# A change to a kernel

A Trainium2 kernel in raw Bass. Each change is traced through the code before it is run; then its result is given, and at the end why.

## The inputs

From the reference program:

~~~python
D_MODEL = 1024
BATCH = 1
SEQ = 256
DEPTH = 1
DEC_BATCH = 1
DEC_SEQ = 512
PAST_LEN = 128
GRID_W = 64
N_MEM = 256
ATT_HEADS = 8
ATT_KV_HEADS = 2
HEAD_DIM = 64
ATT_WIDTH = ATT_HEADS * HEAD_DIM
KV_WIDTH = ATT_KV_HEADS * HEAD_DIM
Q_BLOCK = 128
ROPE_THETA = 10000.0
ROPE_AXIS_DIM = HEAD_DIM // 2
CONV_WIDTH = D_MODEL - ATT_WIDTH
CONV_KSIZE = 31
MIX_WIDTH = ATT_WIDTH + CONV_WIDTH
IN_WIDTH = ATT_WIDTH + 2 * KV_WIDTH + 2 * CONV_WIDTH
MEM_HEADS = 4
MEM_HEAD_DIM = D_MODEL // MEM_HEADS
N_GROUPS = 4
EXPERTS_PER_GROUP = 8
N_EXPERTS = N_GROUPS * EXPERTS_PER_GROUP
TOP_K = 2
D_EXPERT = 256
LN_EPS = 1e-5
RMS_EPS = 1e-6
DEEPNORM_ALPHA = (2.0 * DEPTH) ** 0.25
DEEPNORM_BETA = (8.0 * DEPTH) ** -0.25
kernel_name = 'hybrid_bidir_encoder_gqa_conformer_hmoe'
~~~

The reference program's inputs, by name, type and shape:

~~~text
x_prompt: float32 [1, 256, 1024]
x_sample: float32 [1, 512, 1024]
mem_prompt: float32 [1, 256, 1024]
mem_sample: float32 [1, 256, 1024]
ln_in_g: float32 [1024]
ln_in_b: float32 [1024]
ln_mem_g: float32 [1024]
ln_mem_b: float32 [1024]
w_in: float32 [1, 1024, 1792]
q_norm_g: float32 [1, 64]
k_norm_g: float32 [1, 64]
conv_w: float32 [1, 31, 512]
conv_b: float32 [1, 512]
conv_ln_g: float32 [1, 512]
conv_ln_b: float32 [1, 512]
w_mix_out: float32 [1, 1024, 1024]
ln1_g: float32 [1, 1024]
ln1_b: float32 [1, 1024]
w_cq: float32 [1, 1024, 1024]
w_ck: float32 [1, 1024, 1024]
w_cv: float32 [1, 1024, 1024]
w_co: float32 [1, 1024, 1024]
ln2_g: float32 [1, 1024]
ln2_b: float32 [1, 1024]
w_router_g: float32 [1, 1024, 4]
b_router_g: float32 [1, 4]
w_router_e: float32 [1, 4, 1024, 8]
b_router_e: float32 [1, 4, 8]
w_e_gate: float32 [1, 32, 1024, 256]
w_e_up: float32 [1, 32, 1024, 256]
w_e_down: float32 [1, 32, 256, 1024]
ln3_g: float32 [1, 1024]
ln3_b: float32 [1, 1024]
~~~

## The kernel

This version passes the check below. Parts that the changes do not touch are left out, as marked.

~~~python
from contextlib import ExitStack
import concourse.bass as bass
from concourse import mybir
F32 = mybir.dt.float32
I32 = mybir.dt.int32
U32 = mybir.dt.uint32
ALU = mybir.AluOpType
ACT = mybir.ActivationFunctionType
AX = mybir.AxisListType
P = 128
D = 1024
KC = D // P
SEQS = ((0, 256), (256, 512))
T = sum(n for _, n in SEQS)
NT = T // P
# ... lines 16 to 19 left out
CONV, TAPS = 512, 31
# ... lines 21 to 25 left out
MHEADS, MHD = 4, 256
GROUPS, EPG = 4, 8
# ... lines 28 to 31 left out
ALPHA = 2.0 ** 0.25
C = P
BLOCKS = T // C
# ... lines 35 to 41 stand in the diff
def weight_slabs(w_in, w_mix, w_ck, w_cv, w_cq, w_co):
    return [("a", w_in[:, 768:1280]), ("g", w_in[:, 1280:1792]), ("q", w_in[:, 0:512]), ("kv", w_in[:, 512:768]),
            ("mix0", w_mix[:, 0:512]), ("mix1", w_mix[:, 512:1024]),
# ... lines 45 to 51 left out
        for pair in range(PAIRS):
# ... lines 53 to 83 left out
        for _ in range(2 if what == "P" else 1):
# ... lines 85 to 89 left out
EXPERT_BLOCKS, RANK_AT = expert_blocks()
NSB = len(EXPERT_BLOCKS)
# ... lines 92 to 97 stand in the diff
    down_at = {j: 4 * j + 7 for j in range(NSB)}
    late = [(gu_at[LAST_BLOCK[n - GU_SLOTS]], 0, n, "gu") for n in range(GU_SLOTS, NE)]
    late += [(down_at[LAST_BLOCK[n - D_SLOTS]], 1, n, "d") for n in range(D_SLOTS, NE)]
    return [(what, n) for _, _, n, what in sorted(late)]
# ... lines 102 to 128 left out
    for kind, units in (("s", SELF), ("x", CROSS)):
# ... lines 130 to 172 left out
def encoder(nc, x, mem, w_slabs, lnp, rope_cos, rope_sin, q_gain, k_gain, cpar_dram, w_router, b_router,
            w_gate, w_up, w_down, y):
# ... lines 175 to 181 stand in the diff
            return ctx.enter_context(nc.sbuf_tensor(name, shape, dt))
        def sem(name):
            return ctx.enter_context(nc.semaphore(name))
        ps = ctx.enter_context(nc.psum_tensor("ps", [P, 8, 512], F32))
        hres = sb("hres", [P, NT, D])
        hT = sb("hT", [P, KC * T])
        cat = sb("cat", [P, KC * T])
        early = sb("early", [P, 8192])
        scr = sb("scr", [P, 6144])
        ring = sb("ring", [P, 3, SLOT])
        gb = sb("gb", [P, 2, D])
# ... lines 193 to 221 left out
        mT = scr[:, 0:4096].rearrange("p (k t) -> p k t", k=KC)
        mgb = scr[:, 4096:6144].rearrange("p (a d) -> p a d", a=2)
        mrow = [memx[:, D * n:D * (n + 1)] for n in range(2)]
        acc = catv[:, CC:2 * CC, :]
        ringf = ring[:, :, :].rearrange("p n c -> p (n c)")
# ... lines 227 to 239 stand in the diff
        ones_c = sb("ones_c", [P, P])
        before = sb("before", [P, P])
        qtab = sb("qtab", [P, 4, 4, 32])
        ktab = sb("ktab", [P, 4, 4, 32])
        qkg = sb("qkg", [P, 2, HD])
        cpar_in = sb("cpar_in", [TAPS + 3, CONV])
        cpar = sb("cpar", [P, CC, TAPS + 3])
        epsv = sb("epsv", [P, 2])
        stats = sb("stats", [P, 2, 2, 6])
# ... lines 249 to 254 stand in the diff
        nmax = sb("nmax", [P, 4])
        rsum = sb("rsum", [P, 4])
        rinv = sb("rinv", [P, 4])
        wr = sb("wr", [P, KC, NR])
        br = sb("br", [P, NR])[:, :]
        tvals = sb("tvals", [P, NT, 2, 2], I32)
        slots = sb("slots", [P, 2, NT], U32)
        tabs = sb("tabs", [P, 4, 2 * NE], U32)
        tab = sb("tab", [P, BLOCKS * NE * 2 + 2], I32)
# ... lines 264 to 269 stand in the diff
                 "fixed": [qtab[:, :, :, :].rearrange("p a b c -> p (a b c)"), 0, 512],
                 "fixed2": [ktab[:, :, :, :].rearrange("p a b c -> p (a b c)"), 0, 512]}
        def rv(*shape, of="early"):
            n, area = 1, areas[of]
            for k in shape:
                n *= k
            a = area[0][:, area[1]:area[1] + n]
            area[1] += n
            assert area[1] <= area[2]
            if len(shape) == 2:
                return a.rearrange("p (a b) -> p a b", a=shape[0])
            if len(shape) == 3:
                return a.rearrange("p (a b c) -> p a b c", a=shape[0], b=shape[1])
            return a
# ... lines 284 to 295 left out
        gsum, pgrp, ev, den = (rv(NT, of="late") for _ in range(4))
        gex = rv(NT, GROUPS, of="late")
# ... lines 298 to 300 left out
        slotf, belowf = rv(NT, of="late"), rv(NT, of="late")
        cnt, keyc, rnk, capc, excess, blocksc, base = (rv(1, of="late") for _ in range(7))
        more = rv(BLOCKS, of="late")
        hitm = rv(BLOCKS, LIST, of="late")
# ... lines 305 to 311 stand in the diff
        ecol = rv(1, of="fixed")
        riotaD = rv(P, of="fixed")
        riota = [riotaD, rv(P, of="fixed2"), rv(P, of="fixed2")]
        jb = rv(BLOCKS, LIST, of="fixed2")
        bank_full = [sem(f"bank_full{b}") for b in range(8)]
        bank_free = [sem(f"bank_free{b}") for b in range(8)]
        first_in = sem("first_in")
        slab_in = [sem(f"slab_in{n}") for n in range(3)]
        x_in = [sem(f"x_in{n}") for n in range(NT)]
        mem_in = [sem(f"mem_in{n}") for n in range(2)]
        gb_in, mgb_in, conv_in, small_in, rope_in = sem("gb_in"), sem("mgb_in"), sem("conv_in"), sem("small_in"), sem("rope_in")
        const_pool, const_ready = sem("const_pool"), sem("const_ready")
        ln_stats, ln_coef, ln_hat, ln_gain, ln_done = (sem(n) for n in
                                                       ("ln_stats", "ln_coef", "ln_hat", "ln_gain", "ln_done"))
        dve_step, pool_step = sem("dve_step"), sem("pool_step")
        conv_done = [sem("conv_done_pool"), sem("conv_done_dve")]
        rqk_ready = sem("rqk_ready")
        u_ready, taps_ready = sem("u_ready"), sem("taps_ready")
        qkv_raw, rot_ready = sem("qkv_raw"), [sem("rot_pool"), sem("rot_dve")]
        tabs_ready = sem("tabs_ready")
        conv_sq, conv_norm, conv_out = sem("conv_sq"), sem("conv_norm"), sem("conv_out")
        max_ready, inv_ready, prob_ready = sem("max_ready"), sem("inv_ready"), sem("prob_ready")
        h2_stored, route_exp, route_const, route_dve = sem("h2_stored"), sem("route_exp"), sem("route_const"), sem("route_dve")
        table_init, slots_ready, table_done, tab_in = sem("table_init"), sem("slots_ready"), sem("table_done"), sem("tab_in")
        counts_in, ctl_ready = sem("counts_in"), sem("ctl_ready")
# ... lines 337 to 343 stand in the diff
            sem(n) for n in ("gu_full", "silu_done", "hid_ready", "down_full", "yo_a", "yo_d"))
# ... lines 345 to 353 stand in the diff
            eng.wait_ge(bank_full[b], n + 1)
            return ps[:, b, :]
        def was_read(eng, key):
            b, n = place[key]
            eng.wait_ge(bank_free[b], n + 1)
        def later(n):
            return not isinstance(n, int) or n >= 1
# ... lines 361 to 365 left out
                          f"cq{j}": ("cq", 4 * j + 3, 1), f"co{j}": ("co", NT - 1, j)}
        LN_X = list(range(NT))
# ... lines 368 to 375 stand in the diff
        def _(sp):
            def bcast(v):
                return v.rearrange("(a d) -> a d", a=1).to_broadcast([P, v.shape[0]])
            def load_gb(n):
                sp.dma_start(gb[:, 0, :], bcast(lnp[2 * n])).then_inc(gb_in, 16)
                sp.dma_start(gb[:, 1, :], bcast(lnp[2 * n + 1])).then_inc(gb_in, 16)
# ... lines 382 to 439 left out
            def load_gu(b, e):
                for off, w in ((0, w_gate), (2048, w_up)):
                    sp.dma_start(wgu[b][:, off:off + 2048],
                                 w[bass.ds(e, 1)].rearrange("e (p k) f -> p (e k f)", p=P)).then_inc(wgu_in[b], 16)
            def load_d(b, e):
                sp.dma_start(wd[b], w_down[bass.ds(e, 1)].rearrange("e (p k) f -> p (e k f)", p=P)).then_inc(wd_in[b], 16)
            def expert(n):
                if n < FIXED:
                    return n
                c = 1 + 2 * LIST + RANK_AT[n - FIXED]
                return sp.value_load(ctl[0:1, c:c + 1], min_val=0, max_val=NE - 1)
# ... lines 451 to 454 left out
            for i in range(NT):
                sp.wait_ge(ln_done, LN_2[i] + 1)
                sp.dma_start(h2_dram[i * P:(i + 1) * P, :], hres[:, i, :]).then_inc(h2_stored, 16)
            full(sp, ("co", NT - 1, 1))
            load_d(1, 1)
            load_gu(3, 3)
            load_d(2, 2)
# ... lines 462 to 470 stand in the diff
                    load_gu(n % GU_SLOTS, expert(n))
                else:
                    sp.wait_ge(down_full, LAST_BLOCK[n - D_SLOTS] + 1)
                    load_d(n % D_SLOTS, expert(n))
# ... lines 475 to 480 left out
            with sp.Fori(0, LIST // 2) as i:
                with sp.If(2 * i < n_over):
                    for b in range(2):
                        e = sp.value_load(ctl[0:1, bass.ds(1 + 2 * i + b, 1)], min_val=0, max_val=NE - 1)
# ... lines 485 to 510 stand in the diff
                pool.wait_ge(ln_done, n - 1)
            elif n >= 2:
                pool.wait_ge(ln_hat, shared(n - 2))
            link(nc.gpsimd.tensor_scalar(lnt[:, :], mv[:, n % 2, 1:2], LN_EPS, None, ALU.add))
            link(nc.gpsimd.tensor_tensor(lnc[:, n % 2, 0:1], lnt[:, :], mhalf[:, 0:1], ALU.pow))
            nc.gpsimd.tensor_scalar(lnc[:, n % 2, 1:2], mv[:, n % 2, 0:1], lnc[:, n % 2, 0:1], -1.0,
                                    ALU.mult, ALU.mult).then_inc(ln_coef, 1)
        def pool_gain(pool, n):
            if n in SHORT:
                return
            rows, g, _ = ln_rows(n)
            gb_wait(pool, n)
            pool.wait_ge(ln_hat, shared(n))
            nc.gpsimd.tensor_tensor(rows, rows, g, ALU.mult).then_inc(ln_gain, 1)
        def act_hat(act, n):
            if n in SHORT:
                return
            rows, _, _ = ln_rows(n)
            act.wait_ge(ln_coef, n + 1)
            nc.scalar.activation(rows, rows, ACT.Identity, bias=lnc[:, n % 2, 1:2],
                                 scale=lnc[:, n % 2, 0:1]).then_inc(ln_hat, 1)
        def dve_stats(dve, n, link):
            rows, _, _ = ln_rows(n)
            if n >= 2:
                dve.wait_ge(ln_coef, n - 1)
            for j in range(2):
                last = nc.vector.bn_stats(stats[:, n % 2, j, :], rows[:, 512 * j:512 * (j + 1)])
            link(last)
            nc.vector.bn_aggr(mv[:, n % 2, :], stats[:, n % 2, :, :]).then_inc(ln_stats, 1)
            if n in SHORT:
                dve.wait_ge(ln_stats, n + 1)
        def dve_bias(dve, n, link):
            rows, g, b = ln_rows(n)
            gb_wait(dve, n)
            if n in SHORT:
                link(nc.vector.scalar_tensor_tensor(out=rows, in0=rows, scalar=mv[:, n % 2, 0:1], in1=g,
                                                    op0=ALU.subtract, op1=ALU.mult))
                dve.wait_ge(ln_coef, n + 1)
                nc.vector.scalar_tensor_tensor(out=rows, in0=rows, scalar=lnc[:, n % 2, 0:1], in1=b,
                                               op0=ALU.mult, op1=ALU.add).then_inc(ln_done, 1)
                return
            dve.wait_ge(ln_gain, shared(n))
            nc.vector.tensor_tensor(rows, rows, b, ALU.add).then_inc(ln_done, 1)
# ... lines 554 to 582 left out
        def _(pool):
            steps = [0]
            def link(ins):
                steps[0] += 1
                ins.then_inc(pool_step, 1)
                pool.wait_ge(pool_step, steps[0])
            g = nc.gpsimd
            link(g.memset(mhalf[:, :], -0.5))
            g.memset(ones[:, :], 1.0).then_inc(const_pool, 1)
            g.memset(ident[:, :], 0.0).then_inc(const_pool, 1)
            g.memset(ones_c[:, :], 1.0 / CONV).then_inc(const_pool, 1)
            g.memset(epsv[:, :], LN_EPS).then_inc(const_pool, 1)
            pool.wait_ge(const_pool, 4)
            g.affine_select(out=ident[:, :], in_=ident[:, :], compare_op=ALU.not_equal, fill=1.0, base=0,
                            pattern=[[-1, P]], channel_multiplier=1).then_inc(const_pool, 1)
            g.affine_select(out=before[:, :], in_=ones[:, :], compare_op=ALU.is_gt, fill=0.0, base=0,
                            pattern=[[1, P]], channel_multiplier=-1).then_inc(const_pool, 1)
# ... lines 600 to 607 stand in the diff
                for k, n in enumerate(ns):
                    pool_coef(pool, n, link)
                    if k >= lag:
                        pool_gain(pool, ns[k - lag])
                for n in ns[len(ns) - lag:]:
                    pool_gain(pool, n)
# ... lines 614 to 619 left out
            pool.sem_inc(tabs_ready, 1)
# ... lines 621 to 647 left out
            def normalise(units, u0, paired):
                for u in range(len(units)):
# ... lines 650 to 652 left out
                    g.tensor_scalar(prob[u % 4][:, 0:width], prob[u % 4][:, 0:width], rinv[:, u % 4:u % 4 + 1],
                                    None, ALU.mult).then_inc(prob_ready, 1)
# ... lines 655 to 657 left out
            for a, st in ((desc, (-1, EPG, EPG)), (eiota, (1, NE, 0)), (thr, (C, BLOCKS, 0)),
                          (bcol, (NE, BLOCKS, -BLOCKS * NE)), (riota[1], (1, P, 0)), (riota[2], (1, P, P)),
                          (krow, (-1, NE, NE - 1))):
                g.iota(a, pattern=[[st[0], st[1]]], base=st[2], channel_multiplier=0,
                       allow_small_or_imprecise_dtypes=True).then_inc(route_const, 1)
            g.iota(riotaD.rearrange("p (h r) -> p h r", h=2), pattern=[[0, 2], [1, P // 2]], base=0, channel_multiplier=0,
                   allow_small_or_imprecise_dtypes=True).then_inc(route_const, 1)
            g.iota(jb, pattern=[[-1, BLOCKS], [1, LIST]], base=0, channel_multiplier=0,
                   allow_small_or_imprecise_dtypes=True).then_inc(route_const, 1)
            g.iota(ecol, pattern=[[0, 1]], base=0, channel_multiplier=1,
# ... lines 668 to 680 stand in the diff
            last_token, last_pair = pool.to_reg(T - 1), pool.to_reg(2 * T - 1)
            def row_index(j, k, dst, signal):
                kind, x, y = EXPERT_BLOCKS[j]
                if kind == "pair":
                    e, f = expert(x), expert(y)
                    g.tensor_tensor(dst[:, :], tabs[:, 0, bass.ds(NE * k + e, 1)], tabs[:, 1, bass.ds(NE * k + f, 1)],
                                    ALU.add).then_inc(signal, 1)
                else:
                    e = expert(x)
                    g.tensor_copy(dst[:, :], tabs[:, 2 + y, bass.ds(NE * k + e, 1)]).then_inc(signal, 1)
                pool.wait_ge(signal, j + 1)
                pool.sem_inc(index_seen, 1)
            def expert(n):
                if n < FIXED:
                    return n
                c = 1 + 2 * LIST + RANK_AT[n - FIXED]
                return pool.value_load(ctl[0:1, c:c + 1], min_val=0, max_val=NE - 1)
# ... lines 698 to 718 stand in the diff
            pool.wait_ge(tabs_done, 1)
            full(pool, ("co", NT - 1, 1))
            gather(0)
# ... lines 722 to 730 stand in the diff
                    pool.wait_ge(table_init, 16)
                    for k in range(2):
                        pool.wait_ge(slots_ready, k + 1)
                        for i in range(NT):
                            g.indirect_dma_start(table_dram, bass.IndirectOffsetOnAxis(ap=slots[:, k, i:i + 1], axis=0),
                                                 tvals[:, i, k, :], None, bounds_check=T * NE - 1,
                                                 oob_is_err=False).then_inc(table_done, 16)
# ... lines 738 to 745 stand in the diff
                    with pool.If(2 * i < n_over):
                        cs = [pool.value_load(ctl[0:1, bass.ds(1 + LIST + 2 * i + b, 1)], min_val=0,
                                              max_val=BLOCKS * NE) for b in range(2)]
                        for b in range(2):
                            pool.wait_ge(rowsT_full, NSB + 2 * i)
                            g.tensor_copy(gidx[b][:, :], col(cs[b])[0]).then_inc(gidx_ready, 1)
                            pool.wait_ge(gidx_ready, NSB + 2 * i + b + 1)
# ... lines 753 to 768 stand in the diff
            def transposed_out(key, dst, n=4):
                bank = full(act, key)
                a.activation(dst, bank[:, 0:n * P].rearrange("p (k t) -> p k t", k=n), ACT.Copy)
            act.wait_ge(const_ready, 1)
            def rows_T(layer, i):
                for j in range(2):
# ... lines 775 to 777 left out
                    a.activation(dst, bank.rearrange("p (k t) -> p k t", k=4), ACT.Copy).then_inc(free(key), 1)
# ... lines 779 to 795 left out
            def taps(c, k0, k1):
                length = SEQS[0][1]
                act.wait_ge(u_ready, c + 1)
                for k in range(k0, k1):
                    n = c * (TAPS - 1) + k - 1
                    src = upad[:, c, k:k + length]
                    if k == 0:
                        a.activation(acc[:, c, 0:length], src, ACT.Identity, bias=cpar[:, c, TAPS:TAPS + 1],
                                     scale=cpar[:, c, 0:1]).then_inc(taps_ready, 1)
# ... lines 805 to 823 left out
            for i in range(NT):
# ... lines 825 to 848 left out
                if i == CONV_AFTER["var"]:
                    for s, (t0, length) in enumerate(SEQS):
                        bank = full(act, ("var", s))
                        a.activation(cstd[:, t0:t0 + length], bank[:, 0:length], ACT.Sqrt,
                                     bias=epsv[:, 0:1]).then_inc(free(("var", s)), 1)
# ... lines 854 to 859 left out
            def exps(kind, units, u0):
# ... lines 861 to 869 left out
                for u, (n, s, h, i, width) in enumerate(units):
# ... lines 871 to 878 left out
                    a.activation(prob[u % 4][:, 0:width], ps[:, place[key][0], 0:width], ACT.Exp,
                                 bias=nmax[:, u % 4:u % 4 + 1],
# ... lines 881 to 889 left out
            def self_exps(k):
                act.wait_ge(max_ready, k + 1)
                for u in (2 * k, 2 * k + 1):
# ... lines 893 to 896 left out
                    a.activation(prob[u % 4][:, 0:width], ps[:, place[key][0], 0:width], ACT.Exp,
                                 bias=nmax[:, u % 4:u % 4 + 1],
# ... lines 899 to 927 left out
            for c in range(KC):
                for s, (t0, length) in enumerate(SEQS):
                    bank = full(act, ("cq", c, s))
                    a.activation(catv[:, c, t0:t0 + length], bank[:, 0:length], ACT.Copy,
                                 scale=MHD ** -0.5).then_inc(free(("cq", c, s)), 1)
# ... lines 933 to 939 left out
            for i in range(NT):
                was_read(act, ("hT", 2, i, 1))
                a.activation(hres[:, i, :], hres[:, i, :], ACT.Copy, scale=ALPHA).then_inc(scaled, 1)
            act.wait_ge(route_dve, 1)
            a.activation(gex, gex, ACT.Exp).then_inc(route_exp, 1)
            act.wait_ge(route_dve, 2)
            a.activation(ev, ev, ACT.Exp).then_inc(route_exp, 1)
            def block_act_T(j, b):
                act.wait_ge(rowsT_full, j + 1)
                a.activation(xT[b][:, 0:4, :], ps[:, 4, :].rearrange("p (k t) -> p k t", k=4),
                             ACT.Copy).then_inc(rowsT_a, 1)
            def block_act(j, b):
                act.wait_ge(gu_full, j + 1)
# ... lines 953 to 971 stand in the diff
                with act.If(2 * i < n_over):
# ... lines 973 to 981 stand in the diff
            steps = [0]
            def link(ins):
                steps[0] += 1
                ins.then_inc(dve_step, 1)
                dve.wait_ge(dve_step, steps[0])
# ... lines 987 to 1090 left out
            def residual(key, i, j):
                bank = full(dve, key)
                rows = hres[:, i, 512 * j:512 * (j + 1)]
# ... lines 1094 to 1117 left out
            dve_bias(dve, LN_2[-1], link)
            dve.wait_ge(small_in, 32)
            bank = full(dve, "route")
            v.tensor_tensor(lg, bank[:, 0:NT * NR].rearrange("p (t n) -> p t n", t=NT),
# ... lines 1122 to 1128 stand in the diff
                return a.rearrange("p (a e) -> p a e", a=1).to_broadcast([P, NT, n])
            def first_max(vals, n, top, mask, tmp, out):
                link(v.tensor_reduce(top, vals, AX.X, ALU.max))
# ... lines 1132 to 1137 left out
            v.tensor_tensor(gex, gl, over(gmx, GROUPS), ALU.subtract).then_inc(route_dve, 1)
# ... lines 1139 to 1144 left out
            v.tensor_tensor(ev, v2, v1, ALU.subtract).then_inc(route_dve, 1)
            v.tensor_tensor(e2, H1, H2, ALU.add).then_inc(route_dve, 1)
# ... lines 1147 to 1152 left out
            for i in range(NT):
                last = v.tensor_reduce(upto[:, i, :], both[:, 0:i + 1, :].rearrange("p t e -> p e t"), AX.X, ALU.add)
            last.then_inc(route_dve, 1)
            at_expert(pick[0], H1)
# ... lines 1157 to 1163 stand in the diff
            was_read(dve, "rank")
            def spread(m):
# ... lines 1166 to 1169 left out
            def tabled(m):
                first = full(dve, ("firstD", "firstA", "firstB")[m])
                if m == 0:
                    v.tensor_scalar(tabs[0:64, 0, :], first[0:64, 0:2 * NE], float(BIG), None, ALU.add)
                    v.tensor_scalar(tabs[64:P, 1, :], first[64:P, 0:2 * NE], float(BIG), None,
                                    ALU.add).then_inc(tabs_done, 1)
                    return
                v.tensor_scalar(tabs[:, 1 + m, :], first[:, 0:2 * NE], float(BIG), None, ALU.add).then_inc(tabs_done, 1)
# ... lines 1178 to 1194 left out
            link(v.tensor_reduce(capc[0:NE], atcap[0:NE], AX.X, ALU.add))
            v.tensor_scalar(capB[0:NE], ones[0:NE], capc[0:NE], None, ALU.mult).then_inc(ranked, 1)
            spread(1)
            bank = full(dve, "order")
# ... lines 1199 to 1204 stand in the diff
            v.tensor_copy(belowf, tokf).then_inc(scratch_done, 1)
            def late_slots():
# ... lines 1207 to 1210 left out
                for k in range(2):
                    link(v.tensor_tensor(rkp, ranks, pk[k], ALU.mult))
                    link(v.tensor_reduce(slotf, rkp, AX.X, ALU.add))
                    link(v.tensor_scalar(belowf, slotf, 0.0, 1.0e5, ALU.is_lt, ALU.mult))
                    link(v.tensor_tensor(slotf, slotf, belowf, ALU.add))
                    v.tensor_copy(slots[:, k, :], slotf).then_inc(slots_ready, 1)
                    dve.wait_ge(slots_ready, k + 1)
# ... lines 1218 to 1231 stand in the diff
                v.tensor_tensor(hitm[0:NE], hitm[0:NE],
                                more[0:NE].rearrange("p (b a) -> p b a", a=1).to_broadcast([NE, BLOCKS, LIST]),
                                ALU.mult).then_inc(counts_in, 1)
# ... lines 1235 to 1251 left out
            def block_dve_T(j, b):
                dve.wait_ge(rowsT_full, j + 1)
                v.tensor_copy(xT[b][:, 4:8, :], ps[:, 5, :].rearrange("p (k t) -> p k t", k=4)).then_inc(rowsT_d, 1)
            def block_dve_hT(j, b):
                dve.wait_ge(hidT_full, j + 1)
                v.tensor_copy(hidT[b], ps[:, 6, 0:2 * P].rearrange("p (k t) -> p k t", k=2)).then_inc(hidT_done, 1)
# ... lines 1258 to 1268 stand in the diff
                    block_dve_hT(m - 1, (m - 1) % 2)
                block_dve(m, m % 2)
# ... lines 1271 to 1285 stand in the diff
                with dve.If(2 * i < n_over):
                    for b in range(2):
# ... lines 1288 to 1312 stand in the diff
            def claim(key):
                b, n = place[key]
# ... lines 1315 to 1725 left out
~~~

## The check

Each version is built for the chip and then run in the instruction-level simulator with its race detector on. The run must end, and the outputs must be finite and agree with the reference within bounds. A version can fail by a data race, a semaphore race, a deadlock, NaN or inf, wrong values, a read of memory that it has not written, or a refusal by the build. The simulator fills memory that was never written with NaN and refuses most reads of bytes that still belong to an earlier tile.

## Change 1, to the kernel above

~~~diff
--- before.py
+++ after.py
@@ -35,7 +35,7 @@
 FIXED = 6
 RANK_CAP = (256,) * 2 + (128,) * 6 + (64,) * 24
 MIX = "BPMPMPMPBPMPMPMPP"
-GU_SLOTS, D_SLOTS = 6, 4
+GU_SLOTS, D_SLOTS = 7, 5
 LIST = 16
 BIG = 4095
 SLOT = KC * 512
@@ -92,6 +92,9 @@
 def experts_of(j):
     kind, a, b = EXPERT_BLOCKS[j]
     return (a, b) if kind == "pair" else (a,)
+SCATTERS = [0]
+for kind, _, _ in EXPERT_BLOCKS:
+    SCATTERS.append(SCATTERS[-1] + (2 if kind == "pair" else 1))
 LAST_BLOCK = {n: max(j for j in range(NSB) if n in experts_of(j)) for n in range(NE)}
 def load_order():
     gu_at = {j: 4 * j for j in range(NSB)}
@@ -175,7 +178,8 @@
     place, bank_uses = plan_banks()
     slab_names = [n for n, _ in w_slabs]
     h2_dram = nc.dram_tensor("h2_rows", [T, D], F32).ap()
-    pair_dram = nc.dram_tensor("pair_rows", [2 * T, D], F32).ap()
+    sum_dram = nc.dram_tensor("sum_rows", [T, D], F32).ap()
+    pw_dram = nc.dram_tensor("pair_weights", [2 * T, 1], F32).ap()
     table_dram = nc.dram_tensor("slot_table", [T * NE, 2], I32).ap()
     with ExitStack() as ctx:
         def sb(name, shape, dt=F32):
@@ -227,13 +231,16 @@
         wgu = [early[:, 0:4096], early[:, 4096:8192], scr[:, 0:4096], ringf[:, 0:4096], cat[:, 0:4096],
                ringf[:, 8192:12288]]
         wd = [scr[:, 4096:6144], ringf[:, 4096:6144], ringf[:, 6144:8192], cat[:, 4096:6144]]
+        hresf = hres[:, :, :].rearrange("p t d -> p (t d)")
+        wgu.append(hresf[:, 0:4096])
+        wd.append(hresf[:, 4096:6144])
         xg = [hT[:, D * n:D * (n + 1)] for n in range(2)]
         xT = [hT[:, D * (2 + n):D * (3 + n)].rearrange("p (k t) -> p k t", k=KC) for n in range(2)]
         yo = [hT[:, D * (4 + n):D * (5 + n)] for n in range(2)]
         act_g = [memx[:, 256 * n:256 * (n + 1)] for n in range(2)]
         hid = [memx[:, 512 + 256 * n:512 + 256 * (n + 1)] for n in range(2)]
         hidT = [memx[:, 1024 + 256 * n:1024 + 256 * (n + 1)].rearrange("p (k t) -> p k t", k=2) for n in range(2)]
-        prow = [(cat if n % 2 == 0 else scr)[:, D * (n // 2):D * (n // 2 + 1)] for n in range(2 * NT)]
+        frow = [cat[:, D * n:D * (n + 1)] for n in range(NT)]
         hot = [hT[:, 4096 + NT * P * n:4096 + NT * P * (n + 1)].rearrange("p (t r) -> p t r", t=NT) for n in range(2)]
         ident = sb("ident", [P, P])
         ones = sb("ones", [P, P])
@@ -249,6 +256,8 @@
         mv = sb("mv", [P, 2, 2])
         lnc = sb("lnc", [P, 2, 2])
         lnt = sb("lnt", [P, 1])
+        mv3 = sb("mv3", [P, NT, 2])
+        lnc3 = sb("lnc3", [P, NT, 3])
         ssq = sb("ssq", [P, NT, NQK])
         rqk = sb("rqk", [P, NT, 2, NQK])
         mhalf = sb("mhalf", [P, NQK])
@@ -264,6 +273,9 @@
         tinit = tab[:, 0:T * NE // P * 2]
         gidx = [sb(f"gidx{n}", [P, 1], U32) for n in range(2)]
         sidx = [sb(f"sidx{n}", [P, 1], U32) for n in range(2)]
+        widx = [sb(f"widx{n}", [P, 1], U32) for n in range(2)]
+        wcol = [sb(f"wcol{n}", [P, 1]) for n in range(2)]
+        other = sb("other", [P, 2], U32)
         ctl = sb("ctl", [1, 1 + 2 * LIST + NE], I32)
         pw = sb("pw", [P, 2, NT])
         areas = {"early": [ring[:, 2, :], 0, SLOT], "late": [gb[:, :, :].rearrange("p a d -> p (a d)"), 0, 2 * D],
@@ -305,7 +317,7 @@
         lst = rv(2 * BLOCKS * LIST, of="late")
         lstb = rv(BLOCKS * LIST, of="late")
         res = rv(1 + 2 * LIST, of="late")
-        tokf, pairf = rv(NT, of="fixed"), rv(NT, of="fixed")
+        tokf, pairf = rv(NT, of="fixed"), [rv(NT, of="fixed"), rv(NT, of="fixed")]
         desc, eiota = rv(EPG, of="fixed"), rv(NE, of="fixed")
         thr, bcol = rv(BLOCKS, of="fixed"), rv(BLOCKS, of="fixed")
         krow, kcol, caprank = rv(NE, of="fixed"), rv(1, of="fixed"), rv(NE, of="fixed")
@@ -337,7 +349,9 @@
         wgu_in = [sem(f"wgu_in{n}") for n in range(GU_SLOTS)]
         wd_in = [sem(f"wd_in{n}") for n in range(D_SLOTS)]
         rows_in = [sem(f"rows_in{n}") for n in range(2)]
-        rows_out = [sem(f"rows_out{n}") for n in range(2)]
+        rows_out = sem("rows_out")
+        weights_in = [sem(f"weights_in{n}") for n in range(2)]
+        widx_ready, pw_ready, pw_stored, sum_init = sem("widx_ready"), sem("pw_ready"), sem("pw_stored"), sem("sum_init")
         gidx_ready, sidx_ready, index_seen = sem("gidx_ready"), sem("sidx_ready"), sem("index_seen")
         rowsT_full, rowsT_a, rowsT_d = sem("rowsT_full"), sem("rowsT_a"), sem("rowsT_d")
         gu_full, silu_done, hid_ready, down_full, yo_a, yo_d = (
@@ -345,9 +359,10 @@
         hidT_full, hidT_done = sem("hidT_full"), sem("hidT_done")
         order_ready, ranked, scratch_done = sem("order_ready"), sem("ranked"), sem("scratch_done")
         hot_ready, tabs_done = sem("hot_ready"), sem("tabs_done")
-        prow_in = [sem(f"prow_in{n}") for n in range(2 * NT)]
-        summed = sem("summed")
-        prow_used, y_out, scaled = sem("prow_used"), sem("y_out"), sem("scaled")
+        frow_in = [sem(f"frow_in{n}") for n in range(NT)]
+        all_summed, y_out, scaled = sem("all_summed"), sem("y_out"), sem("scaled")
+        ln3_stats, ln3_std, ln3_coef, ln3_hat, ln3_gain, ln3_done = (
+            sem(n) for n in ("ln3_stats", "ln3_std", "ln3_coef", "ln3_hat", "ln3_gain", "ln3_done"))
         block = ctx.enter_context(nc.Block())
         def full(eng, key):
             b, n = place[key]
@@ -368,8 +383,7 @@
         LN_1 = [NT + n for n in (0, 2, 4, 6, 8, 9)]
         LN_M = [NT + n for n in (1, 3, 5, 7)]
         LN_2 = [LN_1[-1] + 1 + i for i in range(NT)]
-        LN_3 = [LN_2[-1] + 1 + i for i in range(NT)]
-        SHORT = (LN_X[0], LN_X[1], LN_2[-1], LN_3[-1])
+        SHORT = (LN_X[0], LN_X[1], LN_2[-1])
         def shared(n):
             return n + 1 - len([m for m in SHORT if m <= n])
         @block.sync
@@ -462,9 +476,18 @@
             full(sp, "route")
             load_d(3, 3)
             load_gu(4, 4)
+            for i in range(NT):
+                sp.wait_ge(scaled, i + 1)
+                sp.dma_start(sum_dram[i * P:(i + 1) * P, :], hres[:, i, :]).then_inc(sum_init, 16)
             sp.wait_ge(scratch_done, 1)
             load_gu(5, 5)
+            sp.wait_ge(pw_ready, 1)
+            sp.dma_start(pw_dram.rearrange("(p n) a -> p (n a)", p=P), pw[:, :, :].rearrange("p k t -> p (k t)")
+                         ).then_inc(pw_stored, 16)
+            sp.wait_ge(sum_init, 16 * NT)
+            load_d(4, 4)
             sp.wait_ge(order_ready, 1)
+            load_gu(6, expert(6))
             for what, n in load_order():
                 if what == "gu":
                     sp.wait_ge(gu_full, LAST_BLOCK[n - GU_SLOTS] + 1)
@@ -485,26 +508,24 @@
                         sp.wait_ge(down_full, NSB + 2 * i)
                         load_gu(b, e)
                         load_d(b, e)
-            sp.wait_ge(prow_used, 1)
+            sp.wait_ge(all_summed, 1)
             for i in range(NT):
-                for k in range(2):
-                    n, r = 2 * i + k, k * T + i * P
-                    sp.dma_start(prow[n], pair_dram[r:r + P, :]).then_inc(prow_in[n], 16)
+                sp.dma_start(frow[i], sum_dram[i * P:(i + 1) * P, :]).then_inc(frow_in[i], 16)
             for i in range(NT):
-                sp.wait_ge(ln_done, LN_3[i] + 1)
-                sp.dma_start(y[i * P:(i + 1) * P, :], hres[:, i, :]).then_inc(y_out, 16)
+                sp.wait_ge(ln3_done, i + 1)
+                sp.dma_start(y[i * P:(i + 1) * P, :], frow[i]).then_inc(y_out, 16)
             sp.wait_ge(y_out, 16 * NT)
         def ln_rows(n):
             if n in LN_M:
                 return mrow[LN_M.index(n) % 2], mgb[:, 0, :], mgb[:, 1, :]
-            for ns in (LN_X, LN_1, LN_2, LN_3):
+            for ns in (LN_X, LN_1, LN_2):
                 if n in ns:
                     return hres[:, ns.index(n), :], gb[:, 0, :], gb[:, 1, :]
         def gb_wait(eng, n):
             if n in LN_M:
                 eng.wait_ge(mgb_in, 32)
             else:
-                eng.wait_ge(gb_in, 32 * (1 + [n in ns for ns in (LN_X, LN_1, LN_2, LN_3)].index(True)))
+                eng.wait_ge(gb_in, 32 * (1 + [n in ns for ns in (LN_X, LN_1, LN_2)].index(True)))
         def pool_coef(pool, n, link):
             pool.wait_ge(ln_stats, n + 1)
             if n - 2 in SHORT:
@@ -600,8 +621,12 @@
             pool.wait_ge(const_pool, 6)
             g.memset(upad, 0.0).then_inc(const_ready, 1)
             g.iota(tvals[:, :, :, 0], pattern=[[P, NT], [0, 2]], base=0, channel_multiplier=1).then_inc(const_pool, 1)
-            g.iota(tvals[:, :, :, 1], pattern=[[P, NT], [T, 2]], base=0, channel_multiplier=1).then_inc(const_pool, 1)
-            pool.wait_ge(const_pool, 8)
+            g.iota(tvals[:, :, :, 1], pattern=[[1, NT], [NT, 2]], base=0, channel_multiplier=2 * NT).then_inc(const_pool, 1)
+            g.memset(other[:, :], 0).then_inc(const_pool, 1)
+            pool.wait_ge(const_pool, 9)
+            g.memset(other[64:P, 0:1], BIG).then_inc(const_pool, 1)
+            g.memset(other[0:64, 1:2], BIG).then_inc(const_pool, 1)
+            pool.wait_ge(const_pool, 11)
             link(g.iota(tab[:, BLOCKS * NE * 2:], pattern=[[0, 2]], base=BIG, channel_multiplier=0))
             g.iota(tinit[:, :], pattern=[[0, T * NE // P * 2]], base=BIG, channel_multiplier=0).then_inc(const_ready, 1)
             def norms(ns, lag=1):
@@ -668,13 +693,15 @@
                    allow_small_or_imprecise_dtypes=True).then_inc(route_const, 1)
             g.iota(kcol, pattern=[[0, 1]], base=NE - 1, channel_multiplier=-1,
                    allow_small_or_imprecise_dtypes=True).then_inc(route_const, 1)
-            for a, row0 in ((tokf, 0), (pairf, T)):
-                g.iota(a, pattern=[[P, NT]], base=row0 - BIG, channel_multiplier=1,
+            g.iota(tokf, pattern=[[P, NT]], base=-BIG, channel_multiplier=1,
+                   allow_small_or_imprecise_dtypes=True).then_inc(route_const, 1)
+            for k in range(2):
+                g.iota(pairf[k], pattern=[[1, NT]], base=NT * k - BIG, channel_multiplier=2 * NT,
                        allow_small_or_imprecise_dtypes=True).then_inc(route_const, 1)
             for r0, r1 in ((0, 2), (2, 8), (8, NE)):
                 g.memset(caprank[:, r0:r1], float(RANK_CAP[r0])).then_inc(route_const, 1)
             g.memset(tabs[:, 0:2, :], 0).then_inc(route_const, 1)
-            pool.wait_ge(route_const, 17)
+            pool.wait_ge(route_const, 18)
             g.tensor_scalar(krow[:, 0:FIXED], krow[:, 0:FIXED], -1.0e6, None, ALU.add).then_inc(route_const, 1)
             g.tensor_scalar(kcol[0:FIXED, :], kcol[0:FIXED, :], -1.0e6, None, ALU.add).then_inc(route_const, 1)
             norms(LN_2, lag=0)
@@ -698,21 +725,42 @@
             def rows_to(b):
                 g.indirect_dma_start(xg[b], None, h2_dram, bass.IndirectOffsetOnAxis(ap=gidx[b][:, :], axis=0),
                                      bounds_check=last_token, oob_is_err=False).then_inc(rows_in[b], 16)
-            def rows_from(b):
-                g.indirect_dma_start(pair_dram, bass.IndirectOffsetOnAxis(ap=sidx[b][:, :], axis=0), yo[b], None,
-                                     bounds_check=last_pair, oob_is_err=False).then_inc(rows_out[b], 16)
+            def weights_to(b):
+                g.indirect_dma_start(wcol[b][:, :], None, pw_dram, bass.IndirectOffsetOnAxis(ap=widx[b][:, :], axis=0),
+                                     bounds_check=last_pair, oob_is_err=False).then_inc(weights_in[b], 16)
+            def rows_from(b, n):
+                g.indirect_dma_start(sum_dram, bass.IndirectOffsetOnAxis(ap=sidx[n][:, :], axis=0), yo[b], None,
+                                     bounds_check=last_token, oob_is_err=False, compute_op=ALU.add).then_inc(rows_out, 16)
             def gather(j):
                 if j >= 2:
                     pool.wait_ge(rowsT_full, j - 1)
                 row_index(j, 0, gidx[j % 2], gidx_ready)
                 rows_to(j % 2)
+            def weigh(j):
+                if j >= 2:
+                    pool.wait_ge(weights_in[j % 2], 16 * (j // 2))
+                row_index(j, 1, widx[j % 2], widx_ready)
+                weights_to(j % 2)
             def scatter(j):
-                if j >= 2:
-                    pool.wait_ge(rows_out[j % 2], 16 * (j // 2))
-                row_index(j, 1, sidx[j % 2], sidx_ready)
+                kind, x, y = EXPERT_BLOCKS[j]
+                n = SCATTERS[j]
+                if n:
+                    pool.wait_ge(rows_out, 16 * n)
+                if kind == "pair":
+                    for h, e in enumerate((expert(x), expert(y))):
+                        g.tensor_tensor(sidx[h][:, :], tabs[:, h, bass.ds(e, 1)], other[:, h:h + 1],
+                                        ALU.add).then_inc(sidx_ready, 1)
+                else:
+                    e = expert(x)
+                    g.tensor_copy(sidx[0][:, :], tabs[:, 2 + y, bass.ds(e, 1)]).then_inc(sidx_ready, 1)
+                pool.wait_ge(sidx_ready, SCATTERS[j + 1])
+                pool.sem_inc(index_seen, 1)
                 pool.wait_ge(yo_a, j + 1)
                 pool.wait_ge(yo_d, j + 1)
-                rows_from(j % 2)
+                rows_from(j % 2, 0)
+                if kind == "pair":
+                    pool.wait_ge(rows_out, 16 * (n + 1))
+                    rows_from(j % 2, 1)
             def col(c):
                 return tab[:, bass.ds(2 * c, 1)], tab[:, bass.ds(2 * c + 1, 1)]
             pool.wait_ge(h2_stored, 16 * NT)
@@ -722,9 +770,12 @@
             gather(1)
             pool.wait_ge(tabs_done, 3)
             pool.wait_ge(order_ready, 1)
+            pool.wait_ge(pw_stored, 16)
+            pool.wait_ge(sum_init, 16 * NT)
             for m in range(NSB):
                 if m + 2 < NSB:
                     gather(m + 2)
+                weigh(m)
                 if m >= 1:
                     scatter(m - 1)
                 if m == 2:
@@ -738,8 +789,7 @@
             scatter(NSB - 1)
             pool.wait_ge(ctl_ready, 1)
             pool.wait_ge(tab_in, 16)
-            for b in range(2):
-                pool.wait_ge(rows_out[b], 16 * (NSB // 2))
+            pool.wait_ge(rows_out, 16 * SCATTERS[NSB])
             n_over = pool.value_load(ctl[0:1, 0:1], min_val=0, max_val=LIST)
             with pool.If(n_over > 0):
                 with pool.Fori(0, LIST // 2) as i:
@@ -753,16 +803,23 @@
                             pool.sem_inc(index_seen, 1)
                             rows_to(b)
                         for b in range(2):
-                            g.tensor_copy(sidx[b][:, :], col(cs[b])[1]).then_inc(sidx_ready, 1)
-                            pool.wait_ge(sidx_ready, NSB + 2 * i + b + 1)
+                            g.tensor_copy(widx[b][:, :], col(cs[b])[1]).then_inc(widx_ready, 1)
+                            pool.wait_ge(widx_ready, NSB + 2 * i + b + 1)
+                            pool.sem_inc(index_seen, 1)
+                            weights_to(b)
+                        for b in range(2):
+                            g.tensor_copy(sidx[b][:, :], col(cs[b])[0]).then_inc(sidx_ready, 1)
+                            pool.wait_ge(sidx_ready, SCATTERS[NSB] + 2 * i + b + 1)
                             pool.wait_ge(yo_a, NSB + 2 * i + b + 1)
                             pool.wait_ge(yo_d, NSB + 2 * i + b + 1)
                             pool.sem_inc(index_seen, 1)
-                            rows_from(b)
-                        for b in range(2):
-                            pool.wait_ge(rows_out[b], 16 * (NSB // 2 + 1 + i))
-            pool.sem_inc(prow_used, 1)
-            norms(LN_3)
+                            rows_from(b, b)
+                            pool.wait_ge(rows_out, 16 * (SCATTERS[NSB] + 2 * i + b + 1))
+            pool.sem_inc(all_summed, 1)
+            pool.wait_ge(gb_in, 32 * 4)
+            for i in range(NT):
+                pool.wait_ge(ln3_hat, i + 1)
+                g.tensor_tensor(frow[i], frow[i], gb[:, 0, :], ALU.mult).then_inc(ln3_gain, 1)
         @block.scalar
         def _(act):
             a = nc.scalar
@@ -953,19 +1010,20 @@
                 if not isinstance(j, int) or j >= 2:
                     act.wait_ge(hid_ready, j - 1)
                 a.activation(act_g[b], ps[:, b, 0:FE], ACT.Silu).then_inc(silu_done, 1)
-            def block_act_out(j, b, uses):
+            def block_act_out(j, b, scattered, weighed):
                 act.wait_ge(down_full, j + 1)
-                if later(uses):
-                    act.wait_ge(rows_out[b], 16 * uses)
-                a.activation(yo[b][:, 0:512], ps[:, 2, :], ACT.Copy).then_inc(yo_a, 1)
+                act.wait_ge(weights_in[b], 16 * weighed)
+                if later(scattered):
+                    act.wait_ge(rows_out, 16 * scattered)
+                a.activation(yo[b][:, 0:512], ps[:, 2, :], ACT.Copy, scale=wcol[b][:, 0:1]).then_inc(yo_a, 1)
             block_act_T(0, 0)
             for m in range(NSB):
                 block_act(m, m % 2)
                 if m + 1 < NSB:
                     block_act_T(m + 1, (m + 1) % 2)
                 if m >= 1:
-                    block_act_out(m - 1, (m - 1) % 2, (m - 1) // 2)
-            block_act_out(NSB - 1, (NSB - 1) % 2, (NSB - 1) // 2)
+                    block_act_out(m - 1, (m - 1) % 2, SCATTERS[max(m - 2, 0)], (m + 1) // 2)
+            block_act_out(NSB - 1, (NSB - 1) % 2, SCATTERS[NSB - 2], (NSB + 1) // 2)
             act.wait_ge(ctl_ready, 1)
             n_over = act.value_load(ctl[0:1, 0:1], min_val=0, max_val=LIST)
             with act.Fori(0, LIST // 2) as i:
@@ -973,9 +1031,15 @@
                     for b in range(2):
                         block_act_T(NSB + 2 * i + b, b)
                         block_act(NSB + 2 * i + b, b)
-                        block_act_out(NSB + 2 * i + b, b, NSB // 2 + i)
-            for n in LN_3:
-                act_hat(act, n)
+                        block_act_out(NSB + 2 * i + b, b, SCATTERS[NSB] + 2 * i, NSB // 2 + i + 1)
+            for k in range(NT + 1):
+                if k < NT:
+                    act.wait_ge(ln3_stats, k + 1)
+                    a.activation(lnc3[:, k, 0:1], mv3[:, k, 1:2], ACT.Sqrt, bias=epsv[:, 0:1]).then_inc(ln3_std, 1)
+                if k >= 1:
+                    act.wait_ge(ln3_coef, k)
+                    a.activation(frow[k - 1], frow[k - 1], ACT.Identity, bias=lnc3[:, k - 1, 2:3],
+                                 scale=lnc3[:, k - 1, 1:2]).then_inc(ln3_hat, 1)
         @block.vector
         def _(dve):
             v = nc.vector
@@ -1122,7 +1186,7 @@
                             br.rearrange("p (a n) -> p a n", a=1).to_broadcast([P, NT, NR]),
                             ALU.add).then_inc(free("route"), 1)
             was_read(dve, "route")
-            dve.wait_ge(route_const, 19)
+            dve.wait_ge(route_const, 20)
             def over(a, n):
                 return a.rearrange("p (t a) -> p t a", a=1).to_broadcast([P, NT, n])
             def along(a, n):
@@ -1157,7 +1221,7 @@
             link(at_expert(pick[1], H2))
             pk = [q.rearrange("p t g e -> p t (g e)") for q in pick]
             for k in range(2):
-                for n, rows in enumerate((tokf, (tokf, pairf)[k])):
+                for n, rows in enumerate((tokf, pairf[k])):
                     v.tensor_tensor(held[k][:, :, n, :], pk[k], over(rows, NE), ALU.mult)
             bank = full(dve, "rank")
             v.tensor_copy(ranks, bank[:, 0:NT * NE].rearrange("p (t e) -> p t e", t=NT)).then_inc(free("rank"), 1)
@@ -1199,6 +1263,13 @@
             v.tensor_copy(ctl[:, 1 + 2 * LIST:1 + 2 * LIST + NE], bank[0:1, 0:NE]).then_inc(order_ready, 1)
             bank = full(dve, "caps")
             v.tensor_copy(capr, bank[:, 0:NE])
+            dve.wait_ge(route_exp, 2)
+            link(v.tensor_reduce(gsum, gex, AX.X, ALU.add))
+            link(v.reciprocal(pgrp, gsum))
+            link(v.tensor_scalar(den, ev, 1.0, None, ALU.add))
+            link(v.reciprocal(den, den))
+            link(v.tensor_tensor(pw[:, 0, :], pgrp, den, ALU.mult))
+            v.tensor_tensor(pw[:, 1, :], pw[:, 0, :], ev, ALU.mult).then_inc(pw_ready, 1)
             tabled(1)
             spread(2)
             tabled(2)
@@ -1218,14 +1289,7 @@
                 link(v.tensor_tensor(excess[0:NE], cnt[0:NE], capc[0:NE], ALU.subtract))
                 link(v.tensor_scalar(more[0:NE], thr[0:NE], excess[0:NE], None, ALU.is_lt))
                 v.tensor_reduce(blocksc[0:NE], more[0:NE], AX.X, ALU.add).then_inc(counts_in, 1)
-            def late_weights():
-                dve.wait_ge(route_exp, 2)
-                link(v.tensor_reduce(gsum, gex, AX.X, ALU.add))
-                link(v.reciprocal(pgrp, gsum))
-                link(v.tensor_scalar(den, ev, 1.0, None, ALU.add))
-                link(v.reciprocal(den, den))
-                link(v.tensor_tensor(pw[:, 0, :], pgrp, den, ALU.mult))
-                link(v.tensor_tensor(pw[:, 1, :], pw[:, 0, :], ev, ALU.mult))
+            def late_hits():
                 bank = full(dve, "base")
                 link(v.tensor_copy(base[0:NE], bank[0:NE, 0:1]))
                 link(v.tensor_scalar(hitm[0:NE], jb[0:NE], base[0:NE], None, ALU.is_equal))
@@ -1258,11 +1322,12 @@
             def block_dve(j, b):
                 dve.wait_ge(silu_done, j + 1)
                 v.tensor_tensor(hid[b], act_g[b], ps[:, b, FE:2 * FE], ALU.mult).then_inc(hid_ready, 1)
-            def block_dve_out(j, b, uses):
+            def block_dve_out(j, b, scattered, weighed):
                 dve.wait_ge(down_full, j + 1)
-                if later(uses):
-                    dve.wait_ge(rows_out[b], 16 * uses)
-                v.tensor_copy(yo[b][:, 512:1024], ps[:, 3, :]).then_inc(yo_d, 1)
+                dve.wait_ge(weights_in[b], 16 * weighed)
+                if later(scattered):
+                    dve.wait_ge(rows_out, 16 * scattered)
+                v.tensor_scalar(yo[b][:, 512:1024], ps[:, 3, :], wcol[b][:, 0:1], None, ALU.mult).then_inc(yo_d, 1)
             block_dve_T(0, 0)
             for m in range(NSB):
                 if m >= 1:
@@ -1271,15 +1336,15 @@
                 if m + 1 < NSB:
                     block_dve_T(m + 1, (m + 1) % 2)
                 if m >= 1:
-                    block_dve_out(m - 1, (m - 1) % 2, (m - 1) // 2)
+                    block_dve_out(m - 1, (m - 1) % 2, SCATTERS[max(m - 2, 0)], (m + 1) // 2)
                 if m == 0:
                     late_slots()
                 elif m == 1:
-                    late_weights()
+                    late_hits()
                 elif m == 2:
                     late_list()
             block_dve_hT(NSB - 1, (NSB - 1) % 2)
-            block_dve_out(NSB - 1, (NSB - 1) % 2, (NSB - 1) // 2)
+            block_dve_out(NSB - 1, (NSB - 1) % 2, SCATTERS[NSB - 2], (NSB + 1) // 2)
             dve.wait_ge(ctl_ready, 1)
             n_over = dve.value_load(ctl[0:1, 0:1], min_val=0, max_val=LIST)
             with dve.Fori(0, LIST // 2) as i:
@@ -1288,25 +1353,29 @@
                         block_dve_T(NSB + 2 * i + b, b)
                         block_dve(NSB + 2 * i + b, b)
                         block_dve_hT(NSB + 2 * i + b, b)
-                        block_dve_out(NSB + 2 * i + b, b, NSB // 2 + i)
-            def add_choice(k, c):
-                dve.wait_ge(prow_in[2 * k + c], 16)
-                if c == 1:
-                    dve.wait_ge(summed, 2 * k + 1)
-                v.scalar_tensor_tensor(out=hres[:, k, :], in0=prow[2 * k + c], scalar=pw[:, c, k:k + 1],
-                                       in1=hres[:, k, :], op0=ALU.mult, op1=ALU.add).then_inc(summed, 1)
-            dve.wait_ge(scaled, NT)
-            add_choice(0, 0)
-            for k, n in enumerate(LN_3):
-                add_choice(k, 1)
-                if k + 1 < NT:
-                    add_choice(k + 1, 0)
-                dve.wait_ge(summed, 2 * k + 2)
-                dve_stats(dve, n, link)
-                if k >= 2:
-                    dve_bias(dve, LN_3[k - 2], link)
-            for n in LN_3[-2:]:
-                dve_bias(dve, n, link)
+                        block_dve_out(NSB + 2 * i + b, b, SCATTERS[NSB] + 2 * i, NSB // 2 + i + 1)
+            def stats3(k):
+                dve.wait_ge(frow_in[k], 16)
+                for j in range(2):
+                    last = v.bn_stats(stats[:, k % 2, j, :], frow[k][:, 512 * j:512 * (j + 1)])
+                link(last)
+                v.bn_aggr(mv3[:, k, :], stats[:, k % 2, :, :]).then_inc(ln3_stats, 1)
+            def coef3(k):
+                dve.wait_ge(ln3_std, k + 1)
+                link(v.reciprocal(lnc3[:, k, 1:2], lnc3[:, k, 0:1]))
+                v.scalar_tensor_tensor(out=lnc3[:, k, 2:3], in0=mv3[:, k, 0:1], scalar=-1.0, in1=lnc3[:, k, 1:2],
+                                       op0=ALU.mult, op1=ALU.mult).then_inc(ln3_coef, 1)
+            def bias3(k):
+                dve.wait_ge(ln3_gain, k + 1)
+                v.tensor_tensor(frow[k], frow[k], gb[:, 1, :], ALU.add).then_inc(ln3_done, 1)
+            dve.wait_ge(gb_in, 32 * 4)
+            for k in range(NT + 3):
+                if k < NT:
+                    stats3(k)
+                if 1 <= k <= NT:
+                    coef3(k - 1)
+                if k >= 3:
+                    bias3(k - 3)
         @block.tensor
         def _(pe):
             t = nc.tensor
~~~

### Trace

1. The diff, hunk by hunk.
 - `GU_SLOTS, D_SLOTS = 7, 5`, with `wgu[6]` in `hresf[:, 0:4096]` and `wd[4]` in `hresf[:, 4096:6144]`.
 - `SCATTERS` is added as a prefix count of scatters.
 - `pair_dram` becomes `sum_dram` [768,1024] and `pw_dram` [1536,1].
 - `prow` becomes `frow` in `cat`.
 - New SBUF tensors are `mv3`, `lnc3`, `widx`, `wcol` and `other`; `pairf` becomes two arrays.
 - `rows_out` becomes one semaphore; `weights_in`, `widx_ready`, `pw_ready`, `pw_stored`, `sum_init`, `all_summed`, `frow_in` and `ln3_*` are new.
 - SP stores scaled `hres` and `pw`, preloads two weights, and later loads `frow`.
 - Pool changes `tvals`, `other`, the index builders, gathers weights and scatters with add.
 - ACT and DVE multiply the down output by `wcol`; the pw arithmetic moves earlier; LN_3 is rewritten.

2. Counts. `MIX` has 2 B, 6 M and 9 P, covering 2+6+18 = 26 experts, plus 6 fixed experts in 3 pairs. With a 256 cap as two blocks this fits 4+6+12 = 22 blocks, so `NSB` is 22 (the builder is partly left out, but the old `NSB // 2` needs an even number). `SCATTERS[22]` is 24+10 = 34.

3. Constants. Is the new `route_const` wait of 18 right? The increments are 7 (loop), riotaD, jb, ecol, kcol, tokf, two `pairf`, three `caprank` and tabs: 18. Two more make 20, which DVE waits for. `const_pool` goes 6, then two iotas and a memset to 9, then two memsets to 11. Both agree. The fixed area gains 6 floats and holds roughly 264 of 512.

4. Index layout. `pw` on partition p is [2, 6], stored as row 12p + 6k + t. `pairf[k]` gives 12p + 6k + t - BIG, and `tvals[..., 1]` gives 12p + 6k + t. The last is 12*127+6+5 = 1535, within `last_pair`. An empty slot gives 0 + 4095, beyond both bounds. For a pair, `other[64:P, 0:1]` and `other[0:64, 1:2]` are 4095 over the zeros that `g.memset(tabs[:, 0:2, :], 0)` left, so each of the two scatters keeps its own half. One token may occur in both halves, and the two adds have `pool.wait_ge(rows_out, 16 * (n + 1))` between them. The Trainium skill warns that overlapping accumulates lose additions; one scatter is in flight at a time here.

5. Reuse of `hres` as weights. SP issues the six stores after `scaled`, then `sp.wait_ge(sum_init, 16 * NT)` waits for all 96 before `load_d(4, 4)` and `load_gu(6, expert(6))`. ACT scales only after `was_read(act, ("hT", 2, i, 1))`. The old last users of `hres` (add_choice, LN_3) are removed. `expert(6)` reads `ctl` after `order_ready`. The PE slot waits are in left-out lines, so nothing rests on them.

6. pw arithmetic. `dve.wait_ge(route_exp, 2)` moved with it, every step is linked, and `pw_ready` comes last. SP stores, and Pool waits `pw_stored` 16 before trip 0. ACT's `route_exp` stands before its block loop, so no cycle appears.

7. Pool loop and `wcol` reuse. Can `weigh(m)` overwrite `wcol[m%2]` while block m-2 is being read? Trip m-1 ran `scatter(m-2)`, which waited `yo_a` and `yo_d` >= m-1, so both readers of block m-2 had completed. For m=2, `scatter(0)` in trip 1 supplies it. ACT waits 16*((m+1)//2) for block m-1: block 0 waits 16, block 10 waits 96, block 21 waits 16*11 = 176, with exactly eleven odd gathers. Overflow wants 11+i+1. These agree.

8. `yo` reuse. Block m-1 waits `SCATTERS[m-2]`, everything through block m-3, the last user of that buffer. `sidx` is rewritten only after `rows_out` reaches 16*n. `sidx_ready` is awaited at `SCATTERS[j + 1]`. Orders hold; no semaphore has two gathers in flight.

9. Who writes `wcol` before its first read? The only writer is `weights_to`: an indirect gather with `bounds_check=last_pair, oob_is_err=False`. Rows whose `widx` is 4095 are dropped. No memset of `wcol` appears in any hunk, and the name is new, so no left-out unchanged line can initialise it. Aliases do not apply: it is a separate `nc.sbuf_tensor`.

10. Do such rows exist in the first blocks? 1536 choices over 32 experts average 48, against 64 slots per half block. In block 0 a pair with 48 tokens each leaves partitions 48..63 and 112..127 at 4095. `wcol[0]` there stays NaN. `wcol[1]` is the same at block 1.

11. The reads cover every partition: `a.activation(yo[b][:, 0:512], ps[:, 2, :], ACT.Copy, scale=wcol[b][:, 0:1])` and `v.tensor_scalar(yo[b][:, 512:1024], ps[:, 3, :], wcol[b][:, 0:1], ...)`. NaN rows enter `yo`. Does anything stop them reaching y? The scatter drops exactly those rows, since `sidx` is 4095 where `widx` is, so `sum_dram` stays clean. The skipped gather of `xg` has no such hole: `hT` bytes were written earlier. So the defect is a read of unwritten bytes, harmless to the final numbers but met in block 0.

12. The tail. After `all_summed`, `frow` loads over `cat`, whose weights have been consumed. `stats[k % 2]` is rewritten only after `coef3(k-2)` waited `ln3_std`, hence after that `bn_aggr`. `ln3_coef`, `ln3_hat`, `ln3_gain` and `ln3_done` chain each row; `gb_in` 128 is awaited by Pool and DVE. No fault is found.

13. Weighing. Races, counts and waits close on the lines quoted. The one open fault is step 9: never-written entries of `wcol[0]` are read at the first `block_act_out`, on every schedule. The forecast is a failure by that read, showing as NaN in `yo`. The doubt is whether the check objects when the bad rows are never scattered.

Verdict before the run: it reads memory that it has not written, or goes out of bounds (chance of passing: 36 in 100).

### Result

The version produced NaN or inf.

~~~text
NonfiniteError: wcol0 has 93 nan elements, 72.65625%
~~~

## Trying a fix

Steps 9 to 11 found this fault. The message's `wcol0` is `wcol[0]`: 93 nan elements of 128 are its 72.65625%, so 35 rows were filled. A finite value must stand on every partition before the first gather; one write per buffer on Pool serves both ACT and DVE.

~~~diff
--- before.py
+++ after.py
@@ -628,4 +628,6 @@
             g.memset(other[0:64, 1:2], BIG).then_inc(const_pool, 1)
             pool.wait_ge(const_pool, 11)
+            for n in range(2):
+                link(g.memset(wcol[n][:, :], 0.0))
             link(g.iota(tab[:, BLOCKS * NE * 2:], pattern=[[0, 2]], base=BIG, channel_multiplier=0))
             g.iota(tinit[:, :], pattern=[[0, T * NE // P * 2]], base=BIG, channel_multiplier=0).then_inc(const_ready, 1)
~~~

Both `wcol` buffers become zero on all partitions, and `link` waits for each memset before Pool can issue `weights_to`; readers follow through `weights_in`. Dropped rows then scale by zero or an older finite weight, and the scatter drops them too. `const_pool` and `route_const` keep their counts and no space is added. The risk is a fault hidden behind the NaN, likely in left-out PE slot counts or in the overflow loop. Chance of passing: 82 in 100.

The patched version passed the check.

The run confirms that the never-written `wcol` entries were the only fault this check met; the patched version was not run on a chip. The patch removes the undefined read: both buffers are defined before any gather can be issued. By the code it changes nothing in `y`, since the rows that it makes finite are dropped by the scatter with or without it; it makes the operand defined, and so the check is quiet. The `link` on the first memset also makes Pool wait before the second, slightly more order than needed. No part of the change is given up, and the printed lines show no other such place.

## Why change 1 failed

The deciding rule is that a bounded gather with `oob_is_err=False` leaves the rows of out-of-range indices as they were, so its destination needs a defined value on those rows before an instruction reads them. The check objects to the undefined operand itself. By the code, stale chip bytes would not reach `y`, since the scatter skips the same rows (not run on a chip). Before the change `yo` was copied from `ps` with no per-row factor, so no such operand existed.

The trace in hindsight. The forecast of a failure was right, and by the real cause, though the verdict's class was a read of unwritten memory and the run reported NaN or inf. Steps 9 and 11 decided it.

Step 13's "showing as NaN in `yo`" is not what the run reported: the message names `wcol0`. Step 10's 48 tokens per expert was an average, which would leave 32 empty slots; the run had 93. That block 0 is a pair rested on the left-out `expert_blocks`.

The other counts recompute: 34 scatters, `route_const` 18 and 20, 264 floats, last row 1535, waits 16, 96 and 176. The result settles the doubt whether the check objects to rows that are never scattered.

To carry over. When a change adds a buffer filled only by an indirect gather that silently skips out-of-range indices, check that something initialises it before an instruction reads any row that the gather may have skipped, even if the padded rows are dropped later.
